# A change to a kernel

A Trainium2 kernel in raw Bass. Each change is traced through the code before it is run; then its result is given, and at the end why.

## The inputs

From the reference program:

~~~python
D_MODEL = 1024
BATCH = 1
SEQ = 256
DEPTH = 2
HEAD_DIM = 64
N_MIXERS = 2
DSW_GROUPS = ((128, 1), (512, 4), (2048, 16))
DSW_N_GROUPS = len(DSW_GROUPS)
DSW_HEADS_PER_GROUP = D_MODEL // (2 * HEAD_DIM)
DSW_HEADS = DSW_N_GROUPS * DSW_HEADS_PER_GROUP
DSW_OUT_WIDTH = DSW_HEADS_PER_GROUP * HEAD_DIM
MOBA_HEADS = D_MODEL // HEAD_DIM
MOBA_BLOCK = 256
MOBA_TOPK = 3
MOBA_Q_CHUNK = 32
D_FF = 4 * D_MODEL
REL_BUCKETS = 32
REL_MAX_DISTANCE = 2048
BIAS_HEADS = max(DSW_HEADS, MOBA_HEADS)
N_A_LAYERS = (DEPTH + 1) // 2
N_B_LAYERS = DEPTH // 2
EPS = 1e-6
NEG = -1e30
SCALE = HEAD_DIM ** -0.5
CTX_LEN = 256
GRID_W = 64
ROPE_THETA = 10000.0
QBLK = 128
A_HEADS = (D_MODEL // 2) // HEAD_DIM
A_KV_HEADS = A_HEADS // 4
A_WIDTH = A_HEADS * HEAD_DIM
B_WIDTH = D_MODEL - A_WIDTH
CONV_WIDTH = 31
AB_IN = A_WIDTH + 2 * A_KV_HEADS * HEAD_DIM + 2 * B_WIDTH
C_HEADS = (D_MODEL // 2) // HEAD_DIM
C_KV_HEADS = C_HEADS // 4
C_WIDTH = C_HEADS * HEAD_DIM
WINDOW = 128
def setup_inputs(seed=0):
    out = dict(first_inputs(seed))
    for name, value in second_inputs(seed + 1).items():
        if name != "x":
            out[name + "_2"] = value
    return out
def setup_inputs(seed=0):
    import zlib
    import numpy as np
    out = dict(_drawn_inputs(seed))
    spreads = {}
    factors = {'norm_mix': 4.647,
     'norm_ffn': 3.232,
     'a_q_gain': 8.0,
     'a_k_gain': 8.0,
     'b_q_gain': 8.0,
     'b_k_gain': 8.0,
     'ctx_2': 3.723,
     'mod_b_2': 2.802,
     'ln1_g_2': 8.0,
     'ln2_g_2': 5.759,
     'q_norm_a_2': 8.0,
     'k_norm_a_2': 8.0,
     'conv_b_2': 8.0,
     'conv_ln_g_2': 8.0,
     'conv_ln_b_2': 8.0,
     'q_norm_c_2': 8.0,
     'k_norm_c_2': 22.826,
     'sink_c_2': 8.0,
     'pool_scale_2': 8.0,
     'rt_grp_b_2': 8.0,
     'rt_exp_b_2': 8.0}
    for name, (base, spread) in spreads.items():
        noise = np.random.default_rng([zlib.crc32(name.encode()), seed]).standard_normal(out[name].shape)
        drawn = base * np.exp(spread * noise) if base else spread * noise
        out[name] = jnp.asarray(drawn.astype(out[name].dtype))
    for name, factor in factors.items():
        out[name] = (out[name] * factor).astype(out[name].dtype)
    return out
~~~

## The kernel

This version passes the check below. Parts that the changes do not touch are left out, as marked.

~~~python
from contextlib import ExitStack
import numpy as np
import concourse.bass as bass
from concourse import mybir
def Record(**fields):
    return type("Record", (), fields)
F32, I32, U32 = mybir.dt.float32, mybir.dt.int32, mybir.dt.uint32
ALU, ACT, AX = mybir.AluOpType, mybir.ActivationFunctionType, mybir.AxisListType.X
P = 128
D = 1024
KD = D // P
SEQ = CTX = 256
HD = 64
SCALE = HD ** -0.5
EPS = 1e-6
NEG = -1e30
BANK = 512
# ... lines 18 to 29 left out
EG, EPG = 4, 8
# ... lines 31 to 122 left out
    def tiles(self, n, trips=1):
# ... lines 124 to 133 left out
class Count:
    def __init__(self, eng, sem, start=0):
        self.eng, self.sem, self.n = eng, sem, start
# ... lines 137 to 139 left out
    def wait(self):
        self.eng.wait_ge(self.sem, self.n)
def build(nc, ins, out):
    ctx = ExitStack()
    with ctx:
# ... lines 145 to 163 left out
        hx = sb("hx", [P, 2, D])
        xn = sb("xn", [P, 2, D])
# ... lines 166 to 178 left out
        PS = ctx.enter_context(nc.psum_tensor("PS", [P, 8, BANK], F32))
# ... lines 180 to 182 left out
        ident = C("ident")
        def area(off, *shape):
            n = int(np.prod(shape))
            assert off + n <= ARENA, (off, n)
            a = arena[:, off:off + n]
            if len(shape) == 2:
                return a.rearrange("p (a b) -> p a b", a=shape[0])
            if len(shape) == 3:
                return a.rearrange("p (a b c) -> p a b c", a=shape[0], b=shape[1])
            return a
        XT = area(0, KD, SEQ + CTX)
# ... lines 194 to 202 left out
        tokens_d = dram("tokens_d", (SEQ + CTX, D))
        rows_d = dram("rows_d", (SEQ + CTX, 4, D))
        mod_d = dram("mod_d", (2, 2, 6 * D))
        R = Ring()
# ... lines 207 to 228 left out
        T_cd, T_cdo = R.tiles(3), R.tiles(2)
# ... lines 230 to 234 left out
        def tile_full(eng, tile, i=0):
            eng.wait_ge(full[tile.slot], (use(tile, i) + 1) * 16)
        def tile_used(eng, tile, i=0):
# ... lines 238 to 243 left out
        def norm_stage(src, dst, gain, shift, ready, bank=0, col=0, spare=None):
            s, b = shared("norm", squares=2, root=2, norm=2, turned=4, out_act=4, out_dve=4)
            return Record(src=src, dst=dst, gain=gain, shift=shift, ready=ready, s=s, b=b, bank=bank,
                           squares=[xn[:, t] if spare is None else spare for t in range(2)],
                           total=small[:, col:col + 2], root=small[:, col + 4:col + 6],
                           inverse=small[:, col + 6:col + 8],
                           turned=(s.turned, b.turned + 4),
                           done=[(s.out_act, b.out_act + 4), (s.out_dve, b.out_dve + 4)],
                           read=[(s.norm, b.norm + 2), (s.squares, b.squares + 2)])
        def raw_norm_stage(src, gain, added, order, banks, col, inverse_col):
            rooted = int(order is BY_TOKENS)
            s, b = shared("norm", squares=2, root=rooted, norm=rooted, turned=4, out_act=2, out_dve=2)
            return Record(src=src, gain=gain, added=added, order=order, banks=banks, s=s, b=b,
                          total=small[:, col:col + 2], eps2=small[:, col + 2:col + 4], root=small[:, col + 4:col + 6],
                          inverse=small[:, inverse_col:inverse_col + 2],
# ... lines 259 to 261 left out
        def own_steps(dve):
            return counts.setdefault("own", Count(dve, s_own))
        def at(eng, *events):
            for s, v in events:
                eng.wait_ge(s, v)
        def pe_norm(pe, n):
            for t in range(2):
                pe.wait_ge(n.s.norm, n.b.norm + t + 1)
                for k in range(KD):
                    col = (k % 2) * SEQ + t * P
                    mm = pe.transpose(PS[:, n.bank + k // 2, col:col + P], xn[:, t, k * P:(k + 1) * P], ident)
                    if t == 1 and k % 2:
                        mm.then_inc(n.s.turned, 1)
        def pe_raw_turn(pe, n, i):
# ... lines 276 to 280 left out
            mm.then_inc(n.s.turned, 1)
        def act_raw_out(act, n, i):
            t, h = n.order[i]
            act.wait_ge(n.s.turned, n.b.turned + i + 1)
# ... lines 285 to 287 left out
            out.then_inc(n.s.out_act, 1)
        def dve_raw_out(dve, n, i):
            t, h = n.order[i]
            dve.wait_ge(n.s.turned, n.b.turned + i + 1)
            dve.tensor_tensor(XL[:, 4 * h:4 * h + 4, t * P:(t + 1) * P],
                              PS[:, n.banks[i], :].rearrange("p (k t) -> p k t", k=4),
                              n.gain[:, 4 * h:4 * h + 4].unsqueeze(2).to_broadcast([P, 4, P]), ALU.mult)\
               .then_inc(n.s.out_dve, 1)
        def act_raw_square(act, n, t):
            for h in range(2):
                at(act, *n.added(t, h))
            act.activation(xn[:, t], n.src[:, t], ACT.Square, accum_out=n.total[:, t:t + 1]).then_inc(n.s.squares, 1)
        def act_raw_root(act, n):
            act.wait_ge(n.s.squares, n.b.squares + 2)
            root(act, n.root, n.total, D).then_inc(n.s.root, 1)
        def dve_raw_scales(dve, n):
            dve.wait_ge(n.s.root, n.b.root + 1)
            own = own_steps(dve)
            own(dve.tensor_scalar(n.eps2, n.total, EPS / D, EPS * EPS, ALU.mult, ALU.add))
            dve.reciprocal(n.inverse, n.root).then_inc(n.s.norm, 1)
            own.wait()
        def dve_raw_square_inverse(dve, n):
            dve.wait_ge(n.s.squares, n.b.squares + 2)
            own = own_steps(dve)
            own(dve.tensor_scalar(n.eps2, n.total, 1.0 / D, EPS, ALU.mult, ALU.add))
            own.wait()
            own(dve.reciprocal(n.inverse, n.eps2))
            own.wait()
        def pe_awake(pe, bank, n):
            for _ in range(n):
                pe.matmul(PS[:, bank, :], ones, const[:, 0:BANK], start=True, stop=True)
        def root(act, dst, total, n, eps=None):
# ... lines 320 to 322 left out
        def act_norm_sums(act, n, tiles=(0, 1)):
# ... lines 324 to 327 left out
        def act_norm_sum(act, n, t):
            act.activation(n.squares[t], n.src[:, t], ACT.Square, accum_out=n.total[:, t:t + 1])\
               .then_inc(n.s.squares, 1)
            act.wait_ge(n.s.squares, n.b.squares + t + 1)
            root(act, n.root[:, t:t + 1], n.total[:, t:t + 1], D).then_inc(n.s.root, 1)
        def act_norm(act, n, table_ready=()):
            act_norm_sums(act, n)
            at(act, *table_ready)
            norm_out(act, n, 0)
        def dve_norm_rows(dve, n):
            own = own_steps(dve)
            at(dve, *n.ready)
            for t in range(2):
                dve.wait_ge(n.s.root, n.b.root + t + 1)
                own(dve.reciprocal(n.inverse[:, t:t + 1], n.root[:, t:t + 1]))
                own.wait()
                dve.tensor_scalar(xn[:, t], n.src[:, t], n.inverse[:, t:t + 1], None, ALU.mult)\
                   .then_inc(n.s.norm, 1)
        def dve_norm(dve, n, between=None):
            dve_norm_rows(dve, n)
# ... lines 348 to 353 stand in the diff
                    eng.wait_ge(n.s.turned, n.b.turned + k // 2 + 1)
                src, dst = PS[:, n.bank + k // 2, (k % 2) * SEQ:(k % 2 + 1) * SEQ], n.dst[:, k, :]
                g, b = n.gain[:, k:k + 1], None if n.shift is None else n.shift[:, k:k + 1]
                if half == 0:
                    if b is None:
                        eng.activation(dst, src, ACT.Copy, scale=g).then_inc(n.s.out_act, 1)
                    else:
                        eng.activation(dst, src, ACT.Identity, scale=g, bias=b).then_inc(n.s.out_act, 1)
                elif b is None:
                    eng.tensor_scalar(dst, src, g, None, ALU.mult).then_inc(n.s.out_dve, 1)
                else:
                    eng.tensor_scalar(dst, src, g, b, ALU.mult, ALU.add).then_inc(n.s.out_dve, 1)
        def qkv_stage(src, units, normed, squares, rotated=None, hold=False, raw=None, halves=None):
            n = sum(bool(w.qk) for w in units)
            released = 0 if hold else len({id(w.tile) for w in units})
            s, b = shared("heads", product=len(units) - released, square=n, sum=n,
                          root=n, norm=n, turned=n, out=n, value=sum(w.v is not None for w in units))
# ... lines 371 to 393 left out
        def heads(n, dst, gain=None, rope=None, dup=1):
# ... lines 395 to 425 left out
        def pe_turn_heads(pe, q, w):
            pe.wait_ge(q.s.norm, q.b.norm + w.n + 1)
# ... lines 428 to 470 left out
        def dve_qkv(dve, q, between=None):
            own = own_steps(dve)
            for u, w in enumerate(q.units):
# ... lines 474 to 488 left out
                dst = q.normed[:, w.n % 3, 0:h * w.qk.dup * HD].rearrange("p (h c d) -> p h c d", c=w.qk.dup, d=HD)
# ... lines 490 to 498 left out
                half = HD // 2
# ... lines 500 to 512 left out
        def paired_attention(steps, ready, probs, turned, turned_bank, score_bank, score_bufs, out_bank, biased=True,
                             sinks=None):
# ... lines 515 to 530 left out
        def pe_pairs(pe, a, between=None):
            s, b0, n = a.s, a.b, len(a.steps)
            at(pe, *a.ready)
            for i in range(n + 2):
                if i < n:
                    if i >= a.score_bufs:
                        at(pe, a.read[i - a.score_bufs])
                    for u, col, lhs, rhs in a.steps[i].scores:
                        w = rhs.shape[-1]
                        bank = a.score_bank(i, u) + col // BANK
# ... lines 541 to 558 left out
                if 0 <= j < n:
                    blocks = a.steps[j].width // P
                    for m in range(2 * blocks):
# ... lines 562 to 564 left out
                        bank = m // 4
# ... lines 566 to 575 left out
        def pair_scores(a, i, u):
            bank = a.score_bank(i, u)
            return PS[:, bank:bank + 2, :].rearrange("p a b -> p (a b)")[:, 0:a.steps[i].width]
        def act_pairs(act, a, between=None):
            s, b0, n = a.s, a.b, len(a.steps)
            for i in range(n + 1):
                if i < n:
                    for u in range(2):
                        p = a.probs(i, u)
                        if a.biased:
                            act.wait_ge(s.top, b0.top + 2 * i + u + 1)
                            src, scale = p, -1.0
                        else:
# ... lines 589 to 591 left out
                            src, scale = pair_scores(a, i, u), SCALE
# ... lines 593 to 652 left out
        def proj_stage(src, units, ready, temp=None, bank=lambda u: u % 8):
            n = len(units)
            s, b = shared("project", product=n - len({id(w.tile) for w in units}),
                          gated=n * (units[0].gate is not None), added=n)
            products = 0
            for u, w in enumerate(units):
                if all(later.tile is not w.tile for later in units[u + 1:]):
                    w.done = (used[w.tile.slot], w.tile.first + 1)
                else:
                    products += 1
                    w.done = (s.product, b.product + products)
            return Record(src=src, units=units, s=s, b=b, ready=ready, done=[(s.added, b.added + n)], bank=bank,
                           temp=temp if temp is not None else xn[:, :, 0:BANK])
        def pe_proj(pe, x, first=0):
            at(pe, *x.ready)
            for u, w in enumerate(x.units):
                if u < first:
                    continue
                tile_full(pe, w.tile)
                if u >= 8:
                    pe.wait_ge(x.s.added, x.b.added + u - 7)
                for i, (k, rhs) in enumerate(w.terms):
                    mm = pe.matmul(PS[:, x.bank(u), :], x.src(k)[:, w.t * P:(w.t + 1) * P], rhs,
                                   start=(i == 0), stop=(i == len(w.terms) - 1))
                mm.then_inc(w.done[0], 1)
        def pe_proj_part(pe, x, u, first, last):
            w = x.units[u]
            tile_full(pe, w.tile)
            for i in range(first, last):
                k, rhs = w.terms[i]
                mm = pe.matmul(PS[:, x.bank(u), :], x.src(k)[:, w.t * P:(w.t + 1) * P], rhs,
                               start=(i == 0), stop=(i == len(w.terms) - 1))
            if last == len(w.terms):
                mm.then_inc(w.done[0], 1)
        def dve_proj(dve, x, units=None):
            for u, w in enumerate(x.units):
                if units is not None and u not in units:
                    continue
                gated = x.temp[:, u % 2, :]
                at(dve, w.done)
                src = PS[:, x.bank(u), :]
                if w.gate is not None:
                    dve.tensor_tensor(gated, src, w.gate, ALU.mult).then_inc(x.s.gated, 1)
                    dve.wait_ge(x.s.gated, x.b.gated + u + 1)
                    src = gated
                dve.tensor_tensor(w.res, w.res, src, ALU.add).then_inc(x.s.added, 1)
# ... lines 699 to 880 left out
        for n in range(9):
            for t in range(2):
                dst = qkT[:, 4 * n:4 * n + 4, t * P:(t + 1) * P] if n < 6 else None
# ... lines 884 to 886 left out
        def paired_steps(pairs, groups, k_pair0, v, bias_of, ready_of, out):
            steps = []
            for p in range(pairs):
                for t in range(2):
                    scores, values, keys = [], [[], []], P * (t + 1)
                    for g in range(groups):
                        c = g * GH // 2 + p
                        for u in range(2):
                            half = slice(u * HD, (u + 1) * HD)
                            scores.append((u, g * keys, qkT[half, c, t * P:(t + 1) * P], qkT[half, k_pair0 + c, 0:keys]))
                            values[u] += [v[:, kt, (2 * c + u) * HD:(2 * c + u + 1) * HD] for kt in range(t + 1)]
                    steps.append(Record(scores=scores, values=values, width=groups * keys,
                                         bias=[bias_of(p, u)[:, :, SEQ - keys:SEQ] for u in range(2)],
# ... lines 900 to 925 left out
        for n in range(6):
            for t in range(2):
                dst = qkT[:, 4 * n:4 * n + 4, t * P:(t + 1) * P] if n < 4 else None
# ... lines 929 to 946 left out
        def pe_logits(pe, m, tiles):
            pe.wait_ge(m.s.weights, m.b.weights + 64)
            for t in tiles:
                for k in range(KD):
                    mm = pe.matmul(PS[:, 4, t * (EG + NE):(t + 1) * (EG + NE)], XT[:, k, t * P:(t + 1) * P],
                                   m.rw[:, k, :], start=(k == 0), stop=(k == KD - 1))
            mm.then_inc(m.s.logits, 1)
# ... lines 954 to 957 left out
        def mid_ready(eng, tile):
            if tile.slot is None:
                eng.wait_ge(tile.loaded, tile.loaded_at)
            else:
                tile_full(eng, tile)
        def mid_done(tile):
            return tile.done if tile.slot is None else used[tile.slot]
        def mid_used(eng, tile):
            if tile.slot is None:
# ... lines 967 to 981 stand in the diff
            for t in range(T):
                mm = pe.matmul(PS[:, 5, (t + 1) * NE:(T + 1) * NE].rearrange("p (t e) -> p t e", e=NE), ones,
                               m.picked[:, t:t + 1, :].to_broadcast([P, T - t, NE]), start=False, stop=(t == T - 1))
            mm.then_inc(s.rank, 1)
            def slot_ids(marks, first, width):
                for half in range(2):
                    for n in range(2 * T):
                        mm = pe.matmul(PS[half * CAP:(half + 1) * CAP, 7, first:first + width], m.slot_hot[:, n, :],
                                       marks[:, n, :], start=(n == 0), stop=(n == 2 * T - 1))
# ... lines 991 to 997 stand in the diff
                                   Xg[0:CAP, u, :].rearrange("p (m k) -> p k m", k=KD)[:, k, :],
                                   ident[0:CAP, 0:CAP], start=True, stop=True, is_transpose=k > 0)
# ... lines 1000 to 1009 left out
            def turn_h(done):
                for k in range(4):
                    mm = pe.matmul(PS[:, 6, k * CAP:(k + 1) * CAP],
                                   hid[CAP:P, :].rearrange("p (m k) -> p k m", k=4)[:, k, :], ident[CAP:P, CAP:P],
# ... lines 1014 to 1093 left out
                    down(0, dn, o.down)
                    pe.wait_ge(o.step, i * STEPS + Y_COPIED)
        def combine_order(T):
# ... lines 1097 to 1109 stand in the diff
                               accum_out=m.gsum[:, t:t + 1]).then_inc(s.group_exp, 1)
            act.wait_ge(s.expert_gap, b0.expert_gap + 1)
            act.activation(m.ratio, m.gap, ACT.Exp).then_inc(s.expert_exp, 1)
# ... lines 1113 to 1119 left out
            def x_out(u, done):
                act.copy(XgT[:, u, :], PS[:, 4 + u, :]).then_inc(done, 1)
            def swish_gate(u, done):
                act.activation(swish[CAP:P, :], PS[0:CAP, u, :], ACT.Silu).then_inc(done, 1)
            def y_out(u, done):
                act.copy(Yo[:, u, :], PS[:, 2 + u, :]).then_inc(done, 1)
# ... lines 1126 to 1177 left out
            for n, t in enumerate(combine_order(T)):
                act.wait_ge(s.fetched[n], (b0.fetched0, b0.fetched2)[n // 2] + 16)
                act.activation(fetched[:, n, 0, :], fetched[:, n, 0, :], ACT.Copy, scale=m.wts[:, 0, t:t + 1])\
                   .then_inc(s.weighted, 1)
        def dve_moe(dve, m, first=None, after=None):
            s, b0, T, n = m.s, m.b, m.tiles, 2 * m.tiles
            step = own_steps(dve)
            def do(ins):
                step(ins)
                step.wait()
            def over(a, shape, *axes):
                for x in axes:
                    a = a.unsqueeze(x)
                return a.to_broadcast(shape)
            def flat(a):
# ... lines 1193 to 1199 stand in the diff
            groups, shape = m.logits[:, :, 0:EG], [P, T, EG]
            do(dve.tensor_reduce(m.gtop, groups, AX, ALU.max))
            do(dve.tensor_tensor(m.gmark, groups, over(m.gtop, shape, 2), ALU.is_equal))
# ... lines 1203 to 1206 left out
            do(dve.scalar_tensor_tensor(m.masked, m.masked, NEG, m.logits[:, :, EG:], ALU.mult, ALU.add))
# ... lines 1208 to 1214 left out
            dve.tensor_tensor(m.picked[:, 0:T, :], m.hot[:, 0], m.hot[:, 1], ALU.add).then_inc(s.picked, 1)
            dve.tensor_scalar(m.ngtop, m.gtop, -1.0, None, ALU.mult).then_inc(s.group_top, 1)
            dve.tensor_tensor(m.gap, m.etop[:, :, 1], m.etop[:, :, 0], ALU.subtract).then_inc(s.expert_gap, 1)
# ... lines 1218 to 1238 left out
                row_done(dve.tensor_scalar(m.row[:, first:last], PS[:, 7, first:last], -2.0, C("half"),
                                           ALU.mult, ALU.add))
# ... lines 1241 to 1275 left out
            def weights():
# ... lines 1277 to 1423 left out
        def shift_of(l, j, which):
            c = l * 96 + j * 48 + 24 * which
            return modT[:, c:c + KD]
        def gain_of(l, j, which):
            c = ((l * 2 + j) * 2 + which) * KD
            return modg[:, c:c + KD]
        second = [Record(l=l) for l in range(2)]
        for L in second:
            l = L.l
            L.s, L.b = shared("layer", rope_loaded=48, rope_ready=6, gate1=16 * (2 - l), gate2=16 * (2 - l))
        s_mod = sems("mod", "rows turned copied gain")
        s_cx = sem("ctx_loaded")
        mod_ready = [(s_mod.copied, 1), (s_mod.gain, 4)]
        L = second[0]
        L.nc = norm_stage(cx, XT[:, :, SEQ:SEQ + CTX], gain_of(0, 1, 0), shift_of(0, 1, 0),
                          [(s_cx, 16)] + mod_ready)
        L.nx = norm_stage(hx, XT[:, :, 0:SEQ], gain_of(0, 0, 0), shift_of(0, 0, 0), f_b.done + mod_ready)
        Tq, Tk = T_ab[0:2]
        def attention_units(Tq, Tk, q_tiles, k_tiles, qg, kg):
            us = []
            for t in q_tiles:
                rope = (rope_tab[:, 0, 0, t * HD:(t + 1) * HD], rope_tab[:, 0, 1, t * HD:(t + 1) * HD]) if t < 2 else None
                us.append(unit(Tq, t, qk=heads(8, qT2[:, :, t * P:(t + 1) * P], rope=rope,
                                               gain=None if rope else vcol(qg))))
            for t in k_tiles:
                rope = (rope_tab[:, 1, 0, t * HD:(t + 1) * HD], rope_tab[:, 1, 1, t * HD:(t + 1) * HD]) if t < 2 else None
                us.append(unit(Tk, t, width=256, qk=heads(2, kT2[:, :, t * P:(t + 1) * P], rope=rope, dup=2,
                                                          gain=None if rope else vcol(kg)), v=v2[:, t, :], v_src=P))
            return us
        L.qc = qkv_stage(XT, attention_units(Tq, Tk, (2, 3), (2, 3), "q_norm_a_2", "k_norm_a_2"), hold=True, **rope_bufs)
        L.q = qkv_stage(XT, attention_units(Tq, Tk, (0, 1), (0, 1), "q_norm_a_2", "k_norm_a_2"), **rope_bufs)
        def grouped_steps(tiles, out, keys_of, bias_of=None):
            steps = []
            for p in range(4):
                kv = p // 2
                for t in range(tiles):
                    k0, k1 = keys_of(t)
                    halves = [slice(u * HD, (u + 1) * HD) for u in range(2)]
                    steps.append(Record(
# ... lines 1463 to 1465 left out
                        bias=[bias_of(t)] * 2 if bias_of else None, bias_ready=[]))
# ... lines 1467 to 1482 left out
        s_conv = sems("conv", "w_rows w_turned w_ready taps diagonal product evicted part pooled mean centred squared var root inverse scaled out")
        CONV_PE, CONV_POOL, CONV_DVE = 3, 2, 2
        parts = [modacc[:, 2, :], modacc[:, 3, :], modbias[:, :]]
        DIAGS = 2 * D // P
        diags = xn[:, :, :].rearrange("p a (n c) -> p (a n) c", c=P)
        glu_done = [(s_glu.out, 8)]
        conv_done = [(s_conv.taps, 2 * CONV_DVE * TAPS), (s_conv.evicted, 1), (s_conv.pooled, TAPS - 1)]
        L.at = second_attention(grouped_steps(4, ot_ab, lambda t: (0, 512) if t < 2 else (SEQ, SEQ + CTX)),
                                L.qc.done + L.q.done + glu_done, 6, biased=False)
        def out_units(T, *groups):
# ... lines 1493 to 1504 stand in the diff
                          spare=area(12544, D))
        pooled_in = area(7168, 2, BANK)
        units = attention_units(T_cd[0], T_cd[1], (0, 1), (0, 1, 2, 3), "q_norm_c_2", "k_norm_c_2")
        units += [unit(T_cd[2], t, v=pooled_in[:, t, :]) for t in range(2)]
        L.q = qkv_stage(XT, units, **rope_bufs)
# ... lines 1510 to 1512 left out
        pooled = xn[:, :, :].rearrange("p a b -> p (a b)")[:, 0:4 * SEQ].rearrange("p (a b) -> p a b", a=4)
        MT1 = area(4096, 8, SEQ)
        s_band = sems("band", "loaded table weights sinks")
        s_pool = sems("pool", "mean copied mixed out")
        sinks = small[:, 128:144].rearrange("p (s h) -> p s h", s=2)
        s_nsinks = sem("sinks_negated")
        L.at = second_attention(
            grouped_steps(2, MT1, lambda t: (0, 512), lambda t: band[:, t:t + 1, :]),
# ... lines 1521 to 1527 stand in the diff
        hid = area(4608, BANK)
        hidT = area(12288, 4, CAP)
        Yo = area(12544, 2, BANK)
        token_rows = area(6144, 2, D)
# ... lines 1532 to 1535 left out
        spare_pieces = (
            dict(gate_a=always_free,
                 down_a=[(area(0, 4, D), 0)],
                 gate_b=[(modacc[:, :, :], 0), (xn[:, :, :].rearrange("p a (b c) -> p (a b) c", c=BANK), 4)],
                 up_b=[(eighths(16576, 4), 0), (eighths(10240, 4), 4)]),
            dict(gate_a=[(eighths(8192, 4), 0), (eighths(15616, 4), 4)],
                 up_a=always_free,
                 down_a=[(area(0, 4, D), 0)],
                 gate_b=[(modacc[:, :, :], 0), (xn[:, :, :].rearrange("p a (b c) -> p (a b) c", c=BANK), 4)],
                 up_b=[(eighths(17664, 3), 0), (modbias[:, :].rearrange("p (a b) -> p a b", a=1), 3),
                       (eighths(10240, 4), 4)]))
        def moe_stage(l, tiles, T):
            m = Record(l=l, tiles=tiles, T=T, over=blocks_most(tiles * P) - NE)
# ... lines 1549 to 1561 stand in the diff
            m.spare = {}
            for n, part in enumerate([p for p in ("gate_a", "up_a", "down_a", "gate_b", "up_b") if p in spare_pieces[l]]):
                pieces = spare_pieces[l][part]
# ... lines 1565 to 1571 left out
            m.s.token_stored = (m.s.token_stored0, m.s.token_stored1)
# ... lines 1573 to 1598 left out
        moes = [moe_stage(0, 4, T_moe[0]),
# ... lines 1600 to 1612 left out
        for name, row in VEC.items():
# ... lines 1614 to 1625 left out
        def vector_loads(eng, loaded, which):
            for dst, src in vector_rows[which]:
                eng.dma_start(dst, src).then_inc(loaded, 16)
        def expert(w, l, e, k):
            return w[l, bass.ds(e, 1), :, :].rearrange("a (p k) n -> p (a k) n", k=k)
        def spare_source(part):
            name, half = part.split("_")
# ... lines 1633 to 1749 left out
        def _(pe):
# ... lines 1751 to 1848 left out
            for u in range(2):
                pe_proj_part(pe, L0.pr, u, 0, 4)
# ... lines 1851 to 1854 left out
            for u in range(2, 6):
                pe_proj_part(pe, L0.pr, u, 0, 4)
            pe.wait_ge(s_conv.out, 4)
            for u in range(6):
# ... lines 1859 to 1872 stand in the diff
            at(pe, *L1.nx.done)
            pe_qkv(pe, L1.q)
            at(pe, *L1.q.done)
            pe_pairs(pe, L1.at)
            at(pe, *L1.at.done)
            at(pe, (s_band.table, 16), (s_band.weights, 16))
# ... lines 1879 to 1883 left out
            mm.then_inc(s_pool.mean, 1)
            pe.wait_ge(s_pool.copied, 1)
            for g in range(4):
# ... lines 1887 to 1898 stand in the diff
            vector_loads(act, s_vfirst, slice(0, 1))
            vector_loads(act, s_vrows, slice(1, N_VACT))
            act.dma_start(diag, ins["shape_diag"]).then_inc(s_diag, 16)
# ... lines 1902 to 1957 left out
            def pool_parts(first, last):
                for k in range(first, min(last, TAPS)):
                    src = glu[:, CONV_POOL, :, k:k + SEQ]
                    if k == 0:
                        act.activation(conv[:, CONV_POOL], src, ACT.Identity, bias=vcol("conv_b_2", CONV_POOL),
                                       scale=convw[:, CONV_POOL, 0:1]).then_inc(s_conv.part, 1)
# ... lines 1964 to 1966 left out
                    act.activation(parts[k % len(parts)].rearrange("p (s t) -> p s t", s=2), src, ACT.Copy,
                                   scale=convw[:, CONV_POOL, k:k + 1]).then_inc(s_conv.part, 1)
# ... lines 1969 to 1974 left out
            act.activation(conv2[:, CONV_PE, :], PS[:, 7, :], ACT.Identity, bias=vcol("conv_b_2", CONV_PE))\
# ... lines 1976 to 1980 left out
            root(act, conv_sq[:, 1, :], PS[:, 7, :], BANK).then_inc(s_conv.root, 1)
            for c in range(4):
                act.wait_ge(s_conv.scaled, c + 1)
                act.activation(MT[:, 4 + c, :], conv2[:, c, :], ACT.Silu, bias=vcol("conv_ln_b_2", c),
                               scale=vcol("conv_ln_g_2", c)).then_inc(s_conv.out, 1)
            at(act, (s_mod.turned, 2), (s_conv.pooled, TAPS - 1), *L0.at.done)
            spare_load(act, moes[0], "gate_a", 0)
            spare_load(act, moes[0], "gate_b", 0)
            spare_load(act, moes[0], "up_b", 0)
# ... lines 1990 to 1997 stand in the diff
            act_norm_sum(act, L1.nx, 0)
            norm_out(act, L1.nc, 0)
            act_norm_sums(act, L1.nx, tiles=(1,))
# ... lines 2001 to 2003 left out
            act.wait_ge(s_pool.mean, 1)
            act.copy(pooled.rearrange("p a b -> p (a b)"), PS[:, 0:2, :].rearrange("p a b -> p (a b)"))\
               .then_inc(s_pool.copied, 1)
            act.wait_ge(s_pool.mixed, 1)
            for g in range(4):
                act.activation(MT1[:, 4 + g, :], PS[:, 2 + g // 2, (g % 2) * SEQ:(g % 2 + 1) * SEQ], ACT.Copy,
                               scale=vcol("pool_scale_2", g)).then_inc(s_pool.out, 1)
            at(act, *L1.at.done)
            spare_load(act, moes[1], "up_a", 0, 1)
            spare_load(act, moes[1], "gate_b", 0)
# ... lines 2014 to 2021 stand in the diff
            dve.memset(silu_c[:, :, :], 0.0).then_inc(s_set, 1)
            dve.memset(ones, 1.0).then_inc(s_set, 1)
# ... lines 2024 to 2046 left out
            def modulation(l, bank):
                dve.wait_ge(s_mod.turned, l + 1)
                dve.tensor_copy(modT[:, l * 96:(l + 1) * 96], PS[:, bank, 0:96]).then_inc(s_mod.copied, 1)
                dve.wait_ge(s_mod.copied, l + 1)
                for j in range(2):
                    for which in range(2):
                        sc = l * 96 + j * 48 + 24 * which + 8
                        dve.scalar_tensor_tensor(gain_of(l, j, which), modT[:, sc:sc + KD], 1.0,
                                                 vcol(("ln1_g_2", "ln2_g_2")[which], l * KD, KD), ALU.add, ALU.mult)\
                           .then_inc(s_mod.gain, 1)
# ... lines 2057 to 2068 left out
            def rope_tables(L):
                dve.wait_ge(L.s.rope_loaded, L.b.rope_loaded + 48)
                for v in range(2):
                    gain = rope_gain[:, v, :]
                    tab = rope_tab[:, v, 0, :].rearrange("p (t d) -> p t d", t=2)
                    dve.tensor_tensor(tab, rope_src[:, 0, :].rearrange("p (t d) -> p t d", t=2),
                                      gain.unsqueeze(1).to_broadcast([P, 2, HD]), ALU.mult).then_inc(L.s.rope_ready, 1)
                    tab = rope_tab[:, v, 1, :].rearrange("p (t d) -> p t d", t=2)
                    src = rope_src[:, 1, :].rearrange("p (t d) -> p t d", t=2)
                    for a, b in ((0, HD // 2), (HD // 2, 0)):
                        dve.tensor_tensor(tab[:, :, a:a + HD // 2], src[:, :, a:a + HD // 2],
                                          gain[:, b:b + HD // 2].unsqueeze(1).to_broadcast([P, 2, HD // 2]),
                                          ALU.mult).then_inc(L.s.rope_ready, 1)
# ... lines 2082 to 2097 left out
            def tap(n):
                stream, k, c = 1 - n // (CONV_DVE * TAPS), n // CONV_DVE % TAPS, n % CONV_DVE
                src, dst = glu[:, c, stream, k:k + SEQ], conv[:, c, stream, :]
# ... lines 2101 to 2130 left out
            for c in range(4):
                dve.scalar_tensor_tensor(conv2[:, c, :], PS[:, 6, :], -1.0 / BANK, conv2[:, c, :], ALU.mult, ALU.add)\
                   .then_inc(s_conv.centred, 1)
            dve.wait_ge(s_conv.root, 1)
            dve.reciprocal(conv_sq[:, 2, :], conv_sq[:, 1, :]).then_inc(s_conv.inverse, 1)
            dve.wait_ge(s_conv.inverse, 1)
            for c in range(4):
                dve.tensor_tensor(conv2[:, c, :], conv2[:, c, :], conv_sq[:, 2, :], ALU.mult)\
                   .then_inc(s_conv.scaled, 1)
            dve.wait_ge(L0.s.gate1, L0.b.gate1 + 32)
            dve_proj(dve, L0.pr, range(4))
# ... lines 2142 to 2150 stand in the diff
            dve_moe(dve, moes[0], first=lambda: rope_tables(L1), after=norms_beside)
            at(dve, L1.nc.turned)
            dve_norm_rows(dve, L1.nx)
# ... lines 2154 to 2156 left out
            at(dve, L1.nx.turned)
            dve_qkv(dve, L1.q)
            dve.wait_ge(s_band.sinks, 16)
            dve.tensor_scalar(sinks[:, 1, :], sinks[:, 0, :], -1.0, None, ALU.mult).then_inc(s_nsinks, 1)
# ... lines 2161 to 2169 stand in the diff
            vector_loads(pool, s_vrows_pool, slice(N_VACT, N_VLOADS))
            pool.wait_ge(s_bsb, 2)
            def bias_store(rows, dst):
                for first in range(0, dst.shape[0], 8):
                    src = bass.AP(tensor=rows.tensor, offset=rows.offset + first * ARENA + P - 1,
                                  ap=[[ARENA, 8], [-1, P], [1, SEQ]])
                    pool.dma_start(dst[first:first + 8], src).then_inc(s_bd, 16)
# ... lines 2177 to 2181 left out
            def bias_load_b(half):
                pool.dma_start(bias_bufs_b[half], bias_b[8 * half:8 * half + 8].rearrange("h p k -> p h k"))\
                    .then_inc(s_bias[half], 16)
# ... lines 2185 to 2206 left out
            def rope_loads(L, q_name, k_name):
                pool.dma_start(rope_src.rearrange("p a b -> p (a b)"), ins["shape_rope"]).then_inc(L.s.rope_loaded, 16)
                for v, name in enumerate((q_name, k_name)):
                    pool.dma_start(rope_gain[:, v, :], ins[name][0:1, :].to_broadcast([P, HD]))\
                        .then_inc(L.s.rope_loaded, 16)
            def gate_loads(L, which, streams, sem):
                c = slice((3 * which + 2) * D, (3 * which + 3) * D)
                for j in range(streams):
                    pool.dma_start(gates[:, j, :], mod_d[L.l, j:j + 1, c].to_broadcast([P, D])).then_inc(sem, 16)
# ... lines 2216 to 2222 left out
            for k in range(1, TAPS):
# ... lines 2224 to 2227 left out
                pool.tensor_tensor(total, total, parts[k % len(parts)], ALU.add).then_inc(s_conv.pooled, 1)
# ... lines 2229 to 2237 left out
            pool.dma_start(pool_w, ins["pool_w_2"][0].rearrange("g c d -> c g d")).then_inc(s_band.weights, 16)
# ... lines 2239 to 2250 left out
    arrays.update(shape_table=table, shape_diag=diag, shape_rope=rope, shape_window=window, shape_pool=band)
    ins = {name: nc.dram_tensor(name, a.shape, mybir.dt.from_np(a.dtype), kind="ExternalInput").ap()
           for name, a in arrays.items()}
# ... lines 2254 to 2256 left out
~~~

## The check

Each version is built for the chip and then run in the instruction-level simulator with its race detector on. The run must end, and the outputs must be finite and agree with the reference within bounds. A version can fail by a data race, a semaphore race, a deadlock, NaN or inf, wrong values, a read of memory that it has not written, or a refusal by the build. The simulator fills memory that was never written with NaN and refuses most reads of bytes that still belong to an earlier tile.

## Change 1, to the kernel above

~~~diff
--- before.py
+++ after.py
@@ -348,6 +348,37 @@
             if between:
                 between()
             norm_out(dve, n, 1)
+        def tile_done(n, t):
+            return [(n.s.out_act, n.b.out_act + 2 * (t + 1)), (n.s.out_dve, n.b.out_dve + 2 * (t + 1))]
+        def pe_norm_tile(pe, n, t):
+            pe.wait_ge(n.s.norm, n.b.norm + t + 1)
+            if t:
+                at(pe, *tile_done(n, t - 1))
+            for k in range(KD):
+                mm = pe.transpose(PS[:, n.bank + k // 4, (k % 4) * P:(k % 4 + 1) * P], xn[:, t, k * P:(k + 1) * P], ident)
+                if k % 4 == 3:
+                    mm.then_inc(n.s.turned, 1)
+        def act_norm_tile(act, n, t):
+            at(act, *n.tile_ready[t])
+            act_norm_sum(act, n, t)
+        def dve_norm_tile(dve, n, t):
+            own = own_steps(dve)
+            dve.wait_ge(n.s.root, n.b.root + t + 1)
+            own(dve.reciprocal(n.inverse[:, t:t + 1], n.root[:, t:t + 1]))
+            own.wait()
+            dve.tensor_scalar(xn[:, t], n.src[:, t], n.inverse[:, t:t + 1], None, ALU.mult).then_inc(n.s.norm, 1)
+        def norm_tile_out(eng, n, t, half):
+            eng.wait_ge(n.s.turned, n.b.turned + 2 * t + half + 1)
+            for i in range(4):
+                k = 4 * half + i
+                src, dst = PS[:, n.bank + half, i * P:(i + 1) * P], n.dst[:, k, t * P:(t + 1) * P]
+                g, b = n.gain[:, k:k + 1], n.shift[:, k:k + 1]
+                if half == 0:
+                    ins = eng.activation(dst, src, ACT.Identity, scale=g, bias=b)
+                else:
+                    ins = eng.tensor_scalar(dst, src, g, b, ALU.mult, ALU.add)
+                if i % 2:
+                    ins.then_inc((n.s.out_act, n.s.out_dve)[half], 1)
         def norm_out(eng, n, half):
             for k in range(4 * half, 4 * half + 4):
                 if k % 2 == 0:
@@ -967,15 +998,22 @@
                 eng.wait_ge(tile.done, tile.done_at)
             else:
                 tile_used(eng, tile)
+        def pe_token(pe, m, n):
+            t, bank = m.token_order[n], m.token_banks[n % 2]
+            if n >= 2:
+                pe.wait_ge(m.s.token_copied, m.b.token_copied + n - 1)
+            for k in range(KD):
+                mm = pe.transpose(PS[:, bank + k // 4, (k % 4) * P:(k % 4 + 1) * P], XT[:, k, t * P:(t + 1) * P], ident)
+            mm.then_inc(m.s.token_turned, 1)
+        def act_token(act, m, n):
+            s, t, bank = m.s, m.token_order[n], m.token_banks[n % 2]
+            act.wait_ge(s.token_turned, m.b.token_turned + n + 1)
+            row = (xn, token_rows)[t // 2][:, t % 2, :]
+            act.copy(row, PS[:, bank:bank + 2, :].rearrange("p a b -> p (a b)")).then_inc(s.token_copied, 1)
+            act.wait_ge(s.token_copied, m.b.token_copied + n + 1)
+            act.dma_start(tokens_d[t * P:(t + 1) * P, :], row).then_inc(s.token_stored[t % 2], 16)
         def pe_moe(pe, m):
             s, b0, T = m.s, m.b, m.tiles
-            for t in range(T):
-                if t >= 2:
-                    pe.wait_ge(s.token_copied, b0.token_copied + t - 1)
-                for k in range(KD):
-                    mm = pe.transpose(PS[:, 2 * (t % 2) + k // 4, (k % 4) * P:(k % 4 + 1) * P],
-                                      XT[:, k, t * P:(t + 1) * P], ident)
-                mm.then_inc(s.token_turned, 1)
             pe.wait_ge(s.picked, b0.picked + 1)
             pe.matmul(PS[:, 5, 0:(T + 1) * NE], C("before"), m.picked.rearrange("p t e -> p (t e)"),
                       start=True, stop=False)
@@ -991,7 +1029,7 @@
                     mm.then_inc(s.ids, 1)
             pe.wait_ge(s.placed, b0.placed + 1)
             slot_ids(m.hot_token.rearrange("p j t e -> p (j t) e"), 0, NE)
-            at(pe, (s.token_copied, T))
+            at(pe, (s.token_copied, b0.token_copied + T))
             def turn_x(u, done):
                 for k in range(KD):
                     mm = pe.matmul(PS[:, 4 + u, k * CAP:(k + 1) * CAP],
@@ -1097,13 +1135,6 @@
             return (2, 3, 0, 1)[4 - T:] if T == 4 else (0, 1)
         def act_moe(act, m):
             s, b0, T = m.s, m.b, m.tiles
-            for t in range(T):
-                act.wait_ge(s.token_turned, b0.token_turned + t + 1)
-                row = (xn, token_rows)[t // 2][:, t % 2, :]
-                act.copy(row, PS[:, 2 * (t % 2):2 * (t % 2) + 2, :].rearrange("p a b -> p (a b)"))\
-                   .then_inc(s.token_copied, 1)
-                act.wait_ge(s.token_copied, b0.token_copied + t + 1)
-                act.dma_start(tokens_d[t * P:(t + 1) * P, :], row).then_inc(s.token_stored[t % 2], 16)
             act.wait_ge(s.group_top, b0.group_top + 1)
             for t in range(T):
                 act.activation(m.gexp[:, t, :], m.logits[:, t, 0:EG], ACT.Exp, bias=m.ngtop[:, t:t + 1],
@@ -1193,7 +1224,7 @@
                 return a.rearrange("p a b -> p (a b)")
             dve.memset(Xg[0:CAP], 0.0).then_inc(s.cleared, 1)
             do(dve.memset(m.picked[:, T, :], 0.0))
-            dve.wait_ge(s.logits, b0.logits + T // 2)
+            dve.wait_ge(s.logits, b0.logits + T)
             dve.wait_ge(s.weights, b0.weights + 64)
             do(dve.tensor_tensor(m.logits, PS[:, 4, 0:T * (EG + NE)].rearrange("p (t e) -> p t e", t=T),
                                  over(m.rb, [P, T, EG + NE], 1), ALU.add))
@@ -1493,12 +1524,13 @@
             return [Record(tile=T[h], t=t, terms=[(k, w8(T[h])[:, k, :]) for k in range(8)],
                             res=(hx, cx)[t // 2][:, t % 2, h * BANK:(h + 1) * BANK],
                             gate=gates[:, t // 2, h * BANK:(h + 1) * BANK])
-                    for tiles in groups for h in range(2) for t in tiles]
+                    for tiles in groups for t in tiles for h in range(2)]
         L.pr = proj_stage(lambda k: ot_ab[:, k, :] if k < 4 else MT[:, k, :], out_units(T_abo, (2, 3), (0, 1)),
                           L.at.done, temp=area(12288, 2, BANK))
         L.nc2 = norm_stage(cx, XT[:, :, SEQ:SEQ + CTX], gain_of(0, 1, 1), shift_of(0, 1, 1),
                            [(L.pr.s.added, L.pr.b.added + 4)])
         L.nx2 = norm_stage(hx, XT[:, :, 0:SEQ], gain_of(0, 0, 1), shift_of(0, 0, 1), L.pr.done)
+        L.nx2.tile_ready = [[(L.pr.s.added, L.pr.b.added + 6 + 2 * t)] for t in range(2)]
         L = second[1]
         L.nc = norm_stage(cx, XT[:, :, SEQ:SEQ + CTX], gain_of(1, 1, 0), shift_of(1, 1, 0), [])
         L.nx = norm_stage(hx, XT[:, :, 0:SEQ], gain_of(1, 0, 0), shift_of(1, 0, 0), [], bank=4, col=8,
@@ -1521,7 +1553,8 @@
             L.q.done + [(s_band.loaded, 16), (s_nsinks, 1)], 7,
             sinks=lambda p, u, sign: sinks[:, (1 - sign) // 2, 2 * p:2 * p + 2][:, u if isinstance(u, slice) else slice(u, u + 1)])
         L.pr = proj_stage(lambda k: MT1[:, k, :], out_units(T_cdo, (0, 1)), L.at.done + [(s_pool.out, 4)])
-        L.nx2 = norm_stage(hx, XT[:, :, 0:SEQ], gain_of(1, 0, 1), shift_of(1, 0, 1), L.pr.done)
+        L.nx2 = norm_stage(hx, XT[:, :, 0:SEQ], gain_of(1, 0, 1), shift_of(1, 0, 1), L.pr.done, bank=5)
+        L.nx2.tile_ready = [[(L.pr.s.added, L.pr.b.added + 2 + 2 * t)] for t in range(2)]
         Xg = area(4096, 2, D)
         XgT = area(6144, 2, BANK)
         swish = area(4096, BANK)
@@ -1549,13 +1582,14 @@
             m.blocks = NE + m.over
             T2, E = tiles // 2 * 16, NE // 2 * 16
             m.s, m.b = shared("moe", token_turned=tiles, token_copied=tiles, token_stored0=T2, token_stored1=T2,
-                              weights=64, logits=tiles // 2, group_top=1, group_exp=tiles, expert_gap=1, expert_exp=1,
+                              weights=64, logits=tiles, group_top=1, group_exp=tiles, expert_gap=1, expert_exp=1,
                               picked=1, rank=1, placed=2, ids=4, routed=3, row_known=2, cleared=1, gathered0=E, gathered1=E,
                               x_turned=NE, xT=NE, swish=NE, hidden=NE, h_turned=NE, hT=NE, y_copied=NE + 2,
                               y_stored0=E, y_stored1=E, stored=1, combined=tiles,
                               fetched0=16, fetched1=16, fetched2=8 * (tiles - 2), fetched3=8 * (tiles - 2),
                               weighted=tiles, weights_ready=1, spare_used=4 + l,
                               spare_loaded=16 * sum(len(pieces) for pieces in spare_pieces[l].values()))
+            m.token_order, m.token_banks = (((0, 2, 1, 3), (2, 0)), ((0, 1), (0, 2)))[l]
             m.o = sems(f"over{l}", "full down_full down gathered step y_stored")
             m.done = [(m.s.combined, m.b.combined + tiles)]
             all_loaded = m.b.spare_loaded + 16 * sum(len(pieces) for pieces in spare_pieces[l].values())
@@ -1859,14 +1893,21 @@
                 pe_proj_part(pe, L0.pr, u, 4, 8)
             at(pe, *L0.nc2.ready)
             pe_norm(pe, L0.nc2)
-            for u in range(6, 8):
-                pe_proj_part(pe, L0.pr, u, 0, 8)
+            pe_proj_part(pe, L0.pr, 6, 0, 8)
             at(pe, *L0.nc2.done)
+            pe_norm_tile(pe, L0.nx2, 0)
+            pe_proj_part(pe, L0.pr, 7, 0, 8)
             pe.wait_ge(L0.pr.s.added, L0.pr.b.added + 5)
-            pe_logits(pe, moes[0], (2, 3))
-            pe_norm(pe, L0.nx2)
+            at(pe, *tile_done(L0.nx2, 0))
+            pe_logits(pe, moes[0], (0,))
+            pe_token(pe, moes[0], 0)
+            pe_logits(pe, moes[0], (2,))
+            pe_norm_tile(pe, L0.nx2, 1)
+            pe_logits(pe, moes[0], (3,))
             at(pe, *L0.nx2.done)
-            pe_logits(pe, moes[0], (0, 1))
+            pe_logits(pe, moes[0], (1,))
+            for n in range(1, 4):
+                pe_token(pe, moes[0], n)
             pe_moe(pe, moes[0])
             pe_norm(pe, L1.nc)
             pe_norm(pe, L1.nx)
@@ -1887,12 +1928,20 @@
                 mm = pe.matmul(PS[:, 2 + g // 2, (g % 2) * SEQ:(g % 2 + 1) * SEQ], pool_w[:, g, :], pooled[:, g, :],
                                start=True, stop=True)
             mm.then_inc(s_pool.mixed, 1)
-            pe_proj(pe, L1.pr)
-            at(pe, *L1.pr.done)
-            pe_awake(pe, 7, 3)
-            pe_norm(pe, L1.nx2)
+            at(pe, *L1.pr.ready)
+            for u in range(3):
+                pe_proj_part(pe, L1.pr, u, 0, 8)
+            pe_norm_tile(pe, L1.nx2, 0)
+            pe_proj_part(pe, L1.pr, 3, 0, 8)
+            at(pe, *tile_done(L1.nx2, 0))
+            pe_logits(pe, moes[1], (0,))
+            pe_token(pe, moes[1], 0)
+            pe_awake(pe, 7, 2)
+            pe_norm_tile(pe, L1.nx2, 1)
+            pe_awake(pe, 7, 1)
             at(pe, *L1.nx2.done)
-            pe_logits(pe, moes[1], (0, 1))
+            pe_logits(pe, moes[1], (1,))
+            pe_token(pe, moes[1], 1)
             pe_moe(pe, moes[1])
         @block.scalar
         def _(act):
@@ -1990,8 +2039,14 @@
             act_root_table(act)
             act_norm(act, L0.nc2)
             at(act, L0.nc2.turned)
-            act_norm(act, L0.nx2)
+            act_norm_tile(act, L0.nx2, 0)
+            norm_tile_out(act, L0.nx2, 0, 0)
+            act_norm_tile(act, L0.nx2, 1)
             spare_load(act, moes[0], "up_b", 1)
+            act_token(act, moes[0], 0)
+            norm_tile_out(act, L0.nx2, 1, 0)
+            for n in range(1, 4):
+                act_token(act, moes[0], n)
             act_moe(act, moes[0])
             act_norm_sums(act, L1.nc)
             act.wait_ge(moes[0].s.combined, moes[0].b.combined + 3)
@@ -2014,8 +2069,13 @@
             spare_load(act, moes[1], "gate_a", 0, 1)
             spare_load(act, moes[1], "up_b", 0, 1)
             act_root_table(act)
-            act_norm(act, L1.nx2)
+            act_norm_tile(act, L1.nx2, 0)
+            norm_tile_out(act, L1.nx2, 0, 0)
+            act_norm_tile(act, L1.nx2, 1)
             spare_load(act, moes[1], "up_b", 2)
+            act_token(act, moes[1], 0)
+            norm_tile_out(act, L1.nx2, 1, 0)
+            act_token(act, moes[1], 1)
             act_moe(act, moes[1])
         @block.vector
         def _(dve):
@@ -2142,9 +2202,13 @@
             dve_norm_rows(dve, L0.nc2)
             dve_proj(dve, L0.pr, range(4, 6))
             norm_out(dve, L0.nc2, 1)
-            dve_proj(dve, L0.pr, range(6, 8))
             at(dve, L0.nc2.turned)
-            dve_norm(dve, L0.nx2)
+            dve_norm_tile(dve, L0.nx2, 0)
+            dve_proj(dve, L0.pr, (6,))
+            norm_tile_out(dve, L0.nx2, 0, 1)
+            dve_proj(dve, L0.pr, (7,))
+            dve_norm_tile(dve, L0.nx2, 1)
+            norm_tile_out(dve, L0.nx2, 1, 1)
             def norms_beside(n):
                 if n == 2:
                     dve_norm_rows(dve, L1.nc)
@@ -2161,9 +2225,13 @@
             dve.wait_ge(s_nsinks, 1)
             dve_pairs(dve, L1.at)
             dve.wait_ge(L1.s.gate1, L1.b.gate1 + 16)
-            dve_proj(dve, L1.pr)
-            at(dve, *L1.pr.done)
-            dve_norm(dve, L1.nx2)
+            dve_proj(dve, L1.pr, range(2))
+            dve_norm_tile(dve, L1.nx2, 0)
+            dve_proj(dve, L1.pr, (2,))
+            norm_tile_out(dve, L1.nx2, 0, 1)
+            dve_proj(dve, L1.pr, (3,))
+            dve_norm_tile(dve, L1.nx2, 1)
+            norm_tile_out(dve, L1.nx2, 1, 1)
             dve_moe(dve, moes[1])
         @block.gpsimd
         def _(pool):
~~~

### Trace

1. Hunks in order.
- New helpers: `tile_done`, `pe_norm_tile` (banks n.bank and n.bank+1, 128-column slots), `act_norm_tile`, `dve_norm_tile`, `norm_tile_out`. They use the norm semaphores and xn.
- New `pe_token` and `act_token` (token_turned, token_copied, token_stored, xn, token_rows). The token loops leave `pe_moe` and `act_moe`.
- The `token_copied` wait gains its base. The DVE waits for `logits` + T, and logits=tiles.
- `out_units` now iterates t outside h. `tile_ready` is added for both nx2 stages, and layer 1's nx2 moves to bank=5.
- `token_order` and `token_banks` are added.
- PE, ACT and DVE bodies interleave proj, norm, logits and tokens, for both layers.

2. Unit order. Layer 0: u0,u1 = t2; u2,u3 = t3; u4,u5 = t0; u6,u7 = t1. The last users of T[0] and T[1] are u6 and u7, leaving six `product` increments, which matches n − 2 = 6. `tile_ready` is added+6 (t0 whole) and added+8 (t1 whole). Layer 1: u0,u1 = t0; u2,u3 = t1; ready at +2 and +4. The thresholds match the rows read by `act_norm_sum`.

3. Norm counts. `pe_norm_tile` increments turned at k=3 and k=7, so 2 per tile and 4 in all, as declared. `norm_tile_out` waits turned + 2t + half + 1: t=0 gives 1 for ACT and 2 for DVE; t=1 gives 3 and 4. It increments at i=1 and i=3, so 2 per tile and 4 per engine. `tile_done(n,0)` is base+2 on both. ScalarE and VectorE queues are strict FIFO, by the Trainium skill's PSUM page, so an i=0 instruction precedes its counted neighbour. The shared bases nc2, nx2, L1.nc, L1.nx, L1.nx2 are used in that order.

4. Layer 0 banks. nc2 occupies banks 0 to 3, and PE takes `at(pe, *L0.nc2.done)` before writing nx2 tile 0 into banks 0 and 1. u7 uses bank 7. Logits go to bank 4 after added+5, which releases u4. Token 0 uses banks 2,3, whose nc2 readers are in nc2.done. Tile 1 rewrites banks 0,1 after tile_done 0. Token 1 takes banks 0,1 after nx2.done. Token 2 takes banks 2,3 after token_copied+1, and token 3 takes banks 0,1 after +2. No bank overlap remains.

5. Does layer 0 overwrite xn too early? ACT's square of tile 0 and DVE's normalise both follow `L0.nc2.turned`. L0.pr passes `temp=area(12288, 2, BANK)`, so `dve_proj(6)` and `dve_proj(7)` stay out of xn. Token 0 is copied to xn[:,0] after token_turned+1, which PE issues after the tile 0 transposes. Token 2 (t=1) writes xn[:,1] after PE has turned tile 1. `temp=area(12288, 2, BANK)` keeps layer 0 clean here.

6. Layer 0 progress. DVE: proj 4,5 reach added+6; ACT roots tile 0; DVE normalises; u6 is already issued by PE; PE turns tile 0 and then runs u7; DVE adds u7; ACT roots tile 1 at added+8. PE then waits tile_done 0, which ACT and DVE give without needing tile 1. ACT waits token_turned+1 after act_norm_tile(1), and PE reaches it via logits(0). No cycle appears. The lines loading router weights are left out.

7. Logits. Layer 0 calls (0,), (2,), (3,), (1,) give 4; layer 1 calls (0,), (1,) give 2. These equal `logits=tiles` and DVE's + T. Whether an omitted line waits on `logits` or on an early token count cannot be seen.

8. `spare_load(act, moes[0], "up_b", 1)` targets eighths(10240, 4). It previously followed norm_out and now follows act_norm_tile(1), which waited for added+8, so every projection matmul has ended. XT and the temp at 12288 lie outside. The body of `spare_load` is left out.

9. Layer 1 banks. Proj u0 to u3 use banks 0 to 3, nx2 uses banks 5 and 6, logits bank 4, pe_awake bank 7. PE has waited `L1.at.done`, and `L1.pr.ready` carries `(s_pool.out, 4)`, so pool readers of banks 2,3 are finished. Token 0 in banks 0,1 follows tile_done 0, hence added+2; token 1 in banks 2,3 follows nx2.done, hence added+4. `pe_moe`'s bank 5 write also follows nx2.done.

10. Layer 1 xn. L1.pr is `proj_stage(lambda k: MT1[:, k, :], out_units(T_cdo, (0, 1)), L.at.done + [(s_pool.out, 4)])` with no temp, so `temp if temp is not None else xn[:, :, 0:BANK]` selects xn. Each unit has a gate, so `dve_proj` writes `gated = x.temp[:, u % 2, :]`:
- u0 writes xn[:,0,0:512], u1 writes xn[:,1,0:512]; both precede the norm.
- ACT squares into xn[:,0] after added+2; DVE `dve_norm_tile(dve, L1.nx2, 0)` fills xn[:,0,0:1024] and raises norm+1.
- DVE `dve_proj(dve, L1.pr, (2,))` then writes u%2 = 0, that is xn[:,0,0:512] again.
- u3 writes xn[:,1,0:512].

11. Is u2's write held until PE has turned tile 0? PE order is u0, u1, u2, then `pe_norm_tile(pe, L1.nx2, 0)`, whose k=0..3 transposes read xn[:,0,0:512] after norm+1. DVE's only wait before the u2 gate is `at(dve, w.done)`. u2 is the last user of T[0], so w.done is the used semaphore raised by u2's last matmul, before the transposes. The turned wait sits in `norm_tile_out(dve, L1.nx2, 0, 1)`, after proj 2. Nothing orders the PE reads against the DVE write. The old code ran all of `dve_proj(dve, L1.pr)` and `L1.pr.done` before normalising, which separated the two uses.

12. Remaining place: u3 writes xn[:,1] before added+4, and ACT squares tile 1 only at added+4, so that half is ordered. The token 0 copy into xn[:,0] needs token_turned+1, and PE gets there only past tile_done 0. That includes DVE's tile 0 output, issued after u2's add, so u2's gated read is finished.

13. Weighing: layer 0 and the counts hold. In layer 1, the u2 gated product overwrites the normalised tile 0 while PE transposes it, with no ordering on any schedule. The values may also come out wrong, but the race detector should meet the unordered DVE write and PE read first. Forecast: a data race on xn[:,0,0:512].

Verdict before the run: it fails with a data race (chance of passing: 4 in 100).

### Result

The version failed with a data race.

~~~text
RaceCondition: Single-core race (core 0)
WRITE(xn) without proper synchronization with prior op READ(xn) which is PE instruction #3770, but this WRITE is only synchronized with PE instructions through #3768.
Prior Instruction I-4833 :  PE Matmult out=[dt.float32@PS_set+2688:[[4096, 128], [1, 128]]] in=[dt.float32@const_set:[[902, 128], [1, 128]], dt.float32@xn_set+128:[[2048, 128], [1, 128]]] start_tensor_calc=True stop_tensor_calc=True is_transpose=True tile_size=(128, 128) tile_position=(0, 0) 
Current Instruction I-9441 : DVE TensorTensor wait:S[tile_used1]>=30 out=[dt.float32@xn_set:[[2048, 128], [1, 512]]] in=[dt.float32@PS_set+1024:[[4096, 128], [1, 512]], dt.float32@arena_set+10240:[[22424, 128], [1, 512]]] op=AluOpType.mult  update:S[project_gated]++1
~~~

## Trying a fix

Step 11 found this fault. PE #3770 is the k=1 transpose, xn+128 into bank 5 column 128. The DVE multiply is u2's gated write to xn, reading bank 2; its `tile_used1>=30` covers PE only through #3768. It must also wait for tile 0's second `turned` increment.

~~~diff
--- before.py
+++ after.py
@@ -2228,4 +2228,5 @@
             dve_proj(dve, L1.pr, range(2))
             dve_norm_tile(dve, L1.nx2, 0)
+            dve.wait_ge(L1.nx2.s.turned, L1.nx2.b.turned + 2)
             dve_proj(dve, L1.pr, (2,))
             norm_tile_out(dve, L1.nx2, 0, 1)
~~~

The wait at `turned` + 2 covers all eight tile 0 transposes, so u2 writes xn only after their reads. PE needs only norm + 1, already issued by DVE, so no cycle appears. The third `turned` increment needs `tile_done` 0, which follows this wait, so no semaphore race arises. ACT copies token 0 into xn only after added + 4. What remains is a fault in `moes[1]` or left-out lines that this race hid; a pass is likely. Chance of passing: 85 in 100.

The patched version passed the check.

The run confirms that the added wait removes the race with no new failure; the patched version was not run on a chip. The wait cures the fault, giving up unit 2's gate and add beside tile 0's transposes. "It must also wait for tile 0's second `turned` increment" is false: columns 0 to 511 feed k = 0 to 3, so the first increment suffices. So would a `temp` in free space outside `xn`, as layer 0 has. The wait for the first increment alone was not run.

## Why change 1 failed

The rule, from the code, is that a write to a shared buffer has to be ordered, by a wait or a chain of waits, after the other engine's last read of what those columns held; a count raised by earlier instructions of that engine does not cover later ones. Before the change, the whole projection ended before the norm filled `xn`. The Trainium skill's overview says that engines run in parallel and synchronise only through semaphores, so a chip could transpose overwritten columns.

The trace in hindsight. The forecast was right, and by the true cause. Steps 10 and 11 decided it, and they hold. The pass of the patched version supports in the simulator the doubts closed in steps 3, 4, 6, 7, 9 and 12: counts, banks, progress and the logits thresholds. Steps 7 and 8 left unprinted lines open, the other logits waits and the body of `spare_load`; the pass shows no fault there in the simulator.

To carry over. When a change interleaves stages that used to run one after the other, resolve every temporary, defaults included, to its buffer, and check that the waits before each temporary write cover, directly or through a chain, every other engine's last read of what those columns held.
